# A change to a kernel

A Trainium2 kernel in Tile. Each change is traced through the code before it is run; then its result is given, and at the end why.

## The inputs

From the reference program:

~~~python
D_MODEL = 1024
BATCH = 1
SEQ = 512
DEPTH = 2
D_MIX = D_MODEL
W_GROUP = D_MIX // 4
HEAD_DIM = 64
ROT_DIM = HEAD_DIM // 4
ROPE_THETA = 500000.0
Q_BLOCK = 128
EPS = 1e-6
DSA_HEADS = W_GROUP // HEAD_DIM
IDX_HEADS = 8
IDX_DIM = 32
IDX_ROT = IDX_DIM // 4
DSA_TOPK = 256
NSA_HEADS = W_GROUP // HEAD_DIM
CMP_LEN = 32
CMP_STRIDE = 16
SLC_BLOCK = 64
SLC_TOPN = 16
WINDOW = 512
CONV_WIDTH = 3
POOL_GROUPS = 4
POOL_WINDOWS = (2, 4, 8, 16)
POOL_CH = W_GROUP // POOL_GROUPS
D_IN = sum(w for _, w in IN_SPLITS)
kernel_name = "hybrid_parallel_dsa_nsa_conv_pool"
take_rows = jax.vmap(lambda a, i: a[i])
_drawn_inputs = setup_inputs
def setup_inputs(seed: int = 0) -> dict:
    key = jax.random.key(seed)
    ks = jax.random.split(key, 11)
    f32 = jnp.float32
    x = jax.random.normal(ks[0], (BATCH, SEQ, D_MODEL), f32)
    norm_w = 1.0 + 0.1 * jax.random.normal(ks[1], (DEPTH, D_MODEL), f32)
    w_in = jax.random.normal(ks[2], (DEPTH, D_MODEL, D_IN), f32) * D_MODEL ** -0.5
    w_out = jax.random.normal(ks[3], (DEPTH, D_MIX, D_MODEL), f32) * D_MIX ** -0.5
    conv_w = jax.random.normal(ks[4], (DEPTH, CONV_WIDTH, W_GROUP), f32) * CONV_WIDTH ** -0.5
    pe_cmp = 0.02 * jax.random.normal(ks[5], (DEPTH, CMP_LEN, HEAD_DIM), f32)
    w_cmp_k = jax.random.normal(ks[6], (DEPTH, CMP_LEN * HEAD_DIM, HEAD_DIM), f32) * (CMP_LEN * HEAD_DIM) ** -0.5
    w_cmp_v = jax.random.normal(ks[7], (DEPTH, CMP_LEN * HEAD_DIM, HEAD_DIM), f32) * (CMP_LEN * HEAD_DIM) ** -0.5
    pool_w = jax.random.normal(ks[8], (DEPTH, POOL_GROUPS, POOL_CH, POOL_CH), f32) * POOL_CH ** -0.5
    pool_scale = 1.0 + 0.1 * jax.random.normal(ks[9], (DEPTH, W_GROUP), f32)
    final_norm_w = 1.0 + 0.1 * jax.random.normal(ks[10], (D_MODEL,), f32)
    return {"x": x, "norm_w": norm_w, "w_in": w_in, "w_out": w_out, "conv_w": conv_w,
            "pe_cmp": pe_cmp, "w_cmp_k": w_cmp_k, "w_cmp_v": w_cmp_v, "pool_w": pool_w,
            "pool_scale": pool_scale, "final_norm_w": final_norm_w}
def setup_inputs(seed=0):
    import zlib
    import numpy as np
    out = dict(_drawn_inputs(seed))
    spreads = {}
    factors = {'pe_cmp': 8.0}
    for name, (base, spread) in spreads.items():
        noise = np.random.default_rng([zlib.crc32(name.encode()), seed]).standard_normal(out[name].shape)
        drawn = base * np.exp(spread * noise) if base else spread * noise
        out[name] = __import__('jax').numpy.asarray(drawn.astype(out[name].dtype))
    for name, factor in factors.items():
        out[name] = (out[name] * factor).astype(out[name].dtype)
    return out
~~~

## The kernel

This version passes the check below. Parts that the changes do not touch are left out, as marked.

~~~python
import inspect
import re
from contextlib import ExitStack
import numpy as np
import concourse.bass as bass
import concourse.tile as tile
from concourse import mybir
from concourse._compat import with_exitstack
F32 = mybir.dt.float32
F32R = mybir.dt.float32r
BF16 = mybir.dt.bfloat16
AF = mybir.ActivationFunctionType
OP = mybir.AluOpType
AX = mybir.AxisListType
PSUM = bass.MemoryType.PSUM
P = 128
T = 512
NT = T // P
DM = 1024
KC = DM // P
DEPTH = 2
HD = 64
NH = 4
IH = 8
ID = 32
TOPK = 128
BIG = 10
# ... lines 28 to 35 stand in the diff
    def cs(pos, half):
        inv = (500000.0 ** (-np.arange(half) / half)).astype(np.float32)
        ang = (pos.astype(np.float32)[:, None] * inv[None, :]).astype(np.float64)
        c, s = np.cos(ang).astype(np.float32), np.sin(ang).astype(np.float32)
        return np.concatenate([c, c, -s, s], axis=1)
    for i in range(NT):
        pos = i * P + np.arange(P)
        tb[:, TB64 + 32 * i : TB64 + 32 * i + 32] = cs(pos, 8)
        tb[:, TB32 + 16 * i : TB32 + 16 * i + 16] = cs(pos, 4)
    tb[:32, TBC : TBC + 32] = cs(16 * np.arange(32) + 31, 8)
    for j in range(2):
        for h in range(2):
            w = (2, 4, 8, 16)[2 * j + h]
            rows = slice(64 * h, 64 * h + 64)
            tb[rows, TBN + 16 * j : TBN + 16 * j + 16] = 1.0 / np.minimum(np.arange(16) + 1, w)
            tb[rows, TBW + j] = 1.0 / w
    return tb
class View:
# ... lines 54 to 62 left out
    def bitcast(self, dt):
        return self._then(self.idx, "bitcast", (dt,), {})
    def to_broadcast(self, shape):
        return self._then(np.broadcast_to(self.idx, shape), "to_broadcast", (shape,), {})
    def rearrange(self, pattern, **sizes):
        def sides(s):
            return [t.strip("()").split() for t in re.findall(r"\([^)]*\)|\S+", s)]
        left, right = (sides(s) for s in pattern.split("->"))
        dims = {}
        for names, size in zip(left, self.shape):
            known = [sizes.get(n) for n in names]
            rest = size // int(np.prod([k for k in known if k]))
            dims.update((n, k if k else rest if len(names) > 1 else size) for n, k in zip(names, known))
        flat = [n for names in left for n in names]
        a = self.idx.reshape([dims[n] for n in flat])
        a = a.transpose([flat.index(n) for names in right for n in names])
        a = a.reshape([int(np.prod([dims[n] for n in names])) for names in right])
        return self._then(a, "rearrange", (pattern,), sizes)
    def region(self):
        n = self.tile.n
        rows = self.idx.reshape(self.idx.shape[0], -1)
        hit = np.zeros(n, bool)
        hit[rows[0] % n] = True
        return int(rows[0, 0]) // n, int(rows[-1, 0]) // n + 1, int.from_bytes(np.packbits(hit).tobytes(), "big")
# ... lines 87 to 93 left out
class Tile:
# ... lines 95 to 104 left out
    def real(self):
        if self.made is None:
# ... lines 107 to 109 left out
class Place:
    def __init__(self, pool, tag, bufs):
        self.pool, self.tag, self.bufs = pool, tag, bufs
# ... lines 113 to 115 left out
    def safe(self, t):
        for k, y in enumerate(self.waiting):
            if y is t:
                return True
            live = sum(1 for h in self.holds if h is not None and h.last >= y.first)
# ... lines 121 to 123 left out
    def tile(self, shape, dtype, name):
        t = Tile(self, shape, dtype, name)
        return t.view
# ... lines 127 to 139 left out
        self.tape, self.eng, self.real = tape, eng, real
# ... lines 141 to 144 left out
START = {"PE": 0, "DVE": 0, "ACT": 800, "POOL": 750, "SP": 800}
# ... lines 146 to 175 left out
class Tape:
# ... lines 177 to 183 left out
                        (("PE", nc.tensor), ("DVE", nc.vector), ("ACT", nc.scalar), ("POOL", nc.gpsimd),
                         ("SP", nc.sync))}
    def tile(self, pool, shape, dtype, name, tag, bufs=1):
        if tag not in self.places:
            self.places[tag] = Place(pool, tag, bufs)
        return self.places[tag].tile(shape, dtype, name)
    def staged(self, fn):
# ... lines 191 to 206 left out
    def record(self, eng, name, args, kw):
# ... lines 208 to 217 left out
        op.before = {}
# ... lines 219 to 228 left out
        for views, writes in ((op.ins, False), (op.outs, True)):
            for v in views:
                r0, r1, bits = v.region()
# ... lines 232 to 261 left out
    def cost(self, op):
# ... lines 263 to 269 left out
        if op.name == "dma_start":
            run = 4 * int(out.shape[-1] if out is not None else n)
            rows = n * (out.shape[0] if out is not None else P) * 4 // run
# ... lines 273 to 336 left out
    def schedule(self):
# ... lines 338 to 342 left out
        order = []
# ... lines 344 to 379 left out
        while len(order) < len(ops):
# ... lines 381 to 408 left out
            order.append(op)
            stale.add(e)
            for t in op.tiles:
                pl = t.place
                if t.slot is None:
# ... lines 414 to 425 left out
            for o in op.behind:
                o.left -= 1
                o.ready = max(o.ready, s + (occ if e == "PE" else op.dur + OWN[e]) if o.eng == e else s + op.seen + o.late)
# ... lines 429 to 432 left out
        return order
# ... lines 434 to 440 left out
    def play(self):
        order = self.schedule()
        for op in order:
            if op.group:
                op.kw["start"] = op.kw["stop"] = False
        for run, flag in ((order, "start"), (order[::-1], "stop")):
# ... lines 447 to 451 left out
        for op in order:
# ... lines 453 to 457 left out
def trunk(ctx: ExitStack, tc: tile.TileContext, x, norm_w, w_in, w_out, conv_w, pe_cmp, w_cmp_k, w_cmp_v,
          pool_w, pool_scale, final_norm_w, table, out):
    tape = Tape(tc.nc)
    x = x[0]
    out = out[0]
    V, S, G, PE, SP = (tape.engines[e] for e in ("DVE", "ACT", "POOL", "PE", "SP"))
    class Pool:
        def __init__(self, name, bufs, space=bass.MemoryType.SB):
            self.name, self.bufs = name, bufs
            self.real = ctx.enter_context(tc.tile_pool(name=name, bufs=1, space=space))
        def tile(self, shape, dtype, name, tag=None, bufs=None):
            return tape.tile(self, shape, dtype, name, tag or name, bufs or self.bufs)
# ... lines 470 to 472 left out
    wk = Pool("wk", 2)
    sm = Pool("sm", 4)
# ... lines 475 to 477 left out
    def nm(s):
        uid[0] += 1
        return f"{s}_{uid[0]}"
    def bank(tag, bufs):
        return pp.tile([P, 512], F32, name=nm(tag), tag=tag, bufs=bufs)
    def f(ap):
        return ap.bitcast(F32)
    def lo(eng, dst, src, hi):
        eng.tensor_sub(dst, src, f(hi))
    def load_w(src, segs, early=None, start=False):
        n = sum(c for _, c in segs)
        stage = res.tile([P, KC, 384], F32, name=nm("ws"), tag=early) if early else None
        @tape.staged
        def part(h):
            if early:
                st = stage[:, 2 * h : 2 * h + 2, :]
            else:
                st = wp.tile([P, 2, 384], F32, name=nm("st"), tag="st", bufs=4)
            o = 0
            for c0, c in segs:
                SP.dma_start(
                    st[:, :, o : o + c],
                    src[h * 256 : (h + 1) * 256, c0 : c0 + c].rearrange("(k p) c -> p k c", p=P))
                o += c
            if start:
                first_loads(h)
            wh = wp.tile([P, 2, 384], F32R, name=nm("wh"), tag="wh", bufs=6)
            wl = wp.tile([P, 2, 384], F32R, name=nm("wl"), tag="wl", bufs=6)
            S.activation(wh[:, :, :n], st[:, :, :n], AF.Copy)
            for k in range(2):
                lo(V if start and k else G, wl[:, k, :n], st[:, k, :n], wh[:, k, :n])
            return [(wh[:, k, :], wl[:, k, :]) for k in range(2)]
        return Weights(part, 2)
    def load_half(src, b, homes):
        @tape.staged
        def part(k):
            st = wp.tile([P, T], F32, name=nm("st"), tag="st", bufs=4)
            SP.dma_start(st, src[k * P : (k + 1) * P, half(b)])
            hi, lw = homes(k)
            S.activation(hi, st, AF.Copy)
            lo(G, lw, st, hi)
            return [(hi, lw)]
# ... lines 520 to 526 stand in the diff
            rh, rl = (v[:, c0 : c0 + n] for v in w[k])
            st, sp = k == order[0], k == order[-1]
# ... lines 529 to 534 stand in the diff
        for k in range(KC):
            lh, ll = (v[:, c0 : c0 + P] for v in w[k])
            PE.matmul(ps, lh, act[0][:, k, :], start=k == 0, stop=False)
            PE.matmul(ps, lh, act[1][:, k, :], start=False, stop=False)
            PE.matmul(ps, ll, act[0][:, k, :], start=False, stop=k == KC - 1)
        return ps
    def half(b):
        return slice(b * T, (b + 1) * T)
    def x_tile():
        return [wk.tile([P, T], F32, name=nm("x"), tag="big", bufs=BIG) for _ in range(2)]
    @tape.staged
    def load_x(xt, src, i):
        for b in range(2):
            SP.dma_start(xt[b], src[i * P : (i + 1) * P, half(b)])
    @tape.staged
    def load_g(eng, row):
        g = [wk.tile([P, T], F32, name=nm("g"), tag="rl", bufs=2) for _ in range(2)]
        for b in range(2):
# ... lines 553 to 559 stand in the diff
    V.memset(ident, 0.0)
    G.affine_select(ident, ident, pattern=[[-1, P]], compare_op=OP.not_equal, fill=1.0, base=0, channel_multiplier=1)
    @tape.staged
    def warm():
        idle = bank("tr", 3)
        for _ in range(WARM):
            PE.transpose(idle[:, :P], ident, ident)
    warm()
    @tape.staged
    def spread():
        pg = bank("tr", 3)
        PE.transpose(pg[:, 0:KC], g_row, ident[0:KC, 0:KC])
        g_col = res.tile([P, KC], F32, name="g_col", tag="sgb")
        V.tensor_copy(g_col, pg[:, 0:KC])
        g = [bank("s", 2) for _ in range(2)]
        for k in range(KC):
            PE.transpose(g[k // 4][:, k % 4 * P : (k % 4 + 1) * P], g_col[:, k : k + 1].to_broadcast([P, P]), ident)
        return g
    g_first = spread()
    tab = const.tile([P, TBL], F32, name="tab")
    mask = const.tile([P, T], F32, name="mask")
    hide = const.tile([P, P], F32, name="hide")
    cbias = const.tile([P, NT, 32], F32, name="cbias")
# ... lines 583 to 588 left out
        return t[:, :, 0], t
    mhalf = const.tile([P, 1], F32, name="mhalf")
    G.memset(mhalf, -0.5)
    far = const.tile([P, 1], F32, name="far")
    G.memset(far, -NEG)
    cw = const.tile([P, DEPTH, 3, 2], F32, name="cw")
    psc = const.tile([P, DEPTH, 2], F32, name="psc")
    gcol = const.tile([P, DEPTH - 1, KC], F32, name="gcol")
    pw = [const.tile([P, DEPTH, 2, P], F32R, name=f"pw{s}") for s in range(2)]
    e_spread = [const.tile([P, NH, P], F32R, name=f"es{s}") for s in range(2)]
# ... lines 599 to 605 stand in the diff
            G.memset(mask, 0.0)
            G.affine_select(mask[:, 384:], mask[:, 384:], pattern=[[-1, P]], compare_op=OP.is_ge, fill=NEG, base=0,
                            channel_multiplier=1)
    @tape.staged
    def late_constants():
        G.memset(cbias, 0.0)
        G.memset(cval, 1.0)
        G.memset(hide, 0.0)
        G.affine_select(hide, hide, pattern=[[-1, P]], compare_op=OP.is_ge, fill=-NEG, base=0, channel_multiplier=1)
        G.affine_select(cbias, cbias, pattern=[[P, NT], [-16, 32]], compare_op=OP.is_ge, fill=NEG, base=-31,
                        channel_multiplier=1)
        G.affine_select(cval, cval, pattern=[[-16, 32]], compare_op=OP.is_ge, fill=0.0, base=-31, channel_multiplier=1)
        for t_ in guarded:
            G.memset(t_[:, :, 1:2], 1.0e-30)
        for t_ in e_spread:
            for o_ in range(2):
                G.memset(f(t_)[HD * o_ : HD * o_ + HD, 1 - o_ :: 2, :], 0.0)
    @tape.staged
    def channel_constants():
        st = wp.tile([P, DEPTH, 2, P], F32, name=nm("st"), tag="st", bufs=4)
        G.memset(st, 0.0)
        for l in range(DEPTH):
            for j in range(2):
                SP.dma_start(cw[:, l, :, j], conv_w[l, :, j * P : (j + 1) * P].rearrange("t p -> p t"))
                for h in range(2):
                    SP.dma_start(st[64 * h : 64 * h + 64, l, j, 64 * h : 64 * h + 64], pool_w[l, 2 * j + h])
# ... lines 632 to 634 left out
        S.activation(pw[0], st, AF.Copy)
        lo(G, pw[1], st, pw[0])
    def mean_sq(xp, acc, last=True):
        junk = wk.tile([P, T], BF16, name=nm("junk"), tag="acc", bufs=3)
        ss = sm.tile([P, 1], F32, name=nm("ss"), tag="ss", bufs=10)
        if last and acc is not None:
            V.tensor_tensor_reduce(out=junk[:, : xp.shape[-1]], in0=xp, in1=xp, scale=1.0 / DM, scalar=acc, op0=OP.mult,
                                   op1=OP.add, accum_out=ss)
            return ss
        S.activation(junk[:, : xp.shape[-1]], xp, AF.Square, scale=DM**-0.5, accum_out=ss)
# ... lines 645 to 651 stand in the diff
            V.tensor_tensor_reduce(out=junk[b], in0=xt[b], in1=xt[b], scale=1.0 / DM, scalar=part[0] if b else EPS,
                                   op0=OP.mult, op1=OP.add, accum_out=part[b])
        ms = part[1]
        G.tensor_tensor(ms, ms, mhalf, OP.pow)
        y = norm_out()
        @tape.staged
        def quarter(q):
            b, c = q // 2, slice(q % 2 * 256, q % 2 * 256 + 256)
            V.scalar_tensor_tensor(y[b][:, c], xt[b][:, c], ms, g[b][:, c], op0=OP.mult, op1=OP.mult)
            ps = bank("tr", 3)
            for j in range(2):
# ... lines 663 to 669 stand in the diff
            quarter(q)
    def norm_out():
        return [wk.tile([P, T], F32, name=nm("xn"), tag=t, bufs=NT) for t in ("qa", "qb")]
    def rms(xt, g, ms=None):
        if ms is None:
            for b in range(2):
                ms = mean_sq(xt[b], ms, False)
        G.tensor_tensor(ms, ms, mhalf, OP.pow)
        y = norm_out()
        for b in range(2):
            if g is None:
                S.activation(y[b], xt[b], AF.Copy, scale=ms)
            else:
                V.scalar_tensor_tensor(y[b], xt[b], ms, g[b], op0=OP.mult, op1=OP.mult)
        return y
    @tape.staged
    def norm_tile(i, xt, g, hT, ms=None, col=None):
        xn = rms(xt, g, ms)
        ts = slice(i * P, (i + 1) * P)
        for b in range(2):
            ps = bank("tr", 3)
            for c in range(4):
                PE.transpose(ps[:, c * P : (c + 1) * P], xn[b][:, c * P : (c + 1) * P], ident)
            p3 = ps.rearrange("p (c t) -> p c t", c=4)
            if col is not None:
                V.tensor_mul(p3, p3, col[:, 4 * b : 4 * b + 4, None].to_broadcast([P, 4, P]))
            S.activation(hT[0][:, 4 * b : 4 * b + 4, ts], p3, AF.Copy)
# ... lines 697 to 703 stand in the diff
        eng.tensor_mul(t1, z[:, :, 0:r], bc(0, r))
        eng.tensor_mul(t2[:, :, 0:half], z[:, :, half:r], bc(r, half))
        eng.tensor_mul(t2[:, :, half:r], z[:, :, 0:half], bc(r + half, half))
        eng.tensor_add(z[:, :, 0:r], t1, t2)
    def pipeline(tasks, depth=4):
        active = []
        more = True
        while more or active:
            if more and len(active) < depth:
                t = next(tasks, None)
                if t is None:
                    more = False
                else:
                    active.append(t)
            active = [t for t in active if next(t, t) is not t]
# ... lines 719 to 725 stand in the diff
        win = w_in[l]
        def tk(i):
            return slice(i * P, (i + 1) * P)
# ... lines 729 to 746 stand in the diff
                q = qiT[j // 2][:, j % 2, :, :]
                r = slice(ID * j, ID * j + ID)
                S.activation(q[0:ID], p3[r], AF.Copy)
                S.activation(q[ID : 2 * ID], p3[r], AF.Copy)
                lo(V, q[2 * ID : 3 * ID], p3[r], q[0:ID])
            yield
            n = P * (i + 1)
            a = wk.tile([P, T], F32, name=nm("acc"), tag="acc", bufs=3)
            acc[i] = a
            for h in range(IH):
                ps = bank("s", 2)
                PE.matmul(ps[:, :n], qiT[h % 4 // 2][0:96, h % 2, h // 4, :], kiT[:, :n], start=True, stop=True)
                S.activation(ps[:, :n], ps[:, :n], AF.Relu)
                V.scalar_tensor_tensor(a[:, :n], ps[:, :n], wi[i][:, h : h + 1],
                                       a[:, :n] if h else mask[:, T - n :], op0=OP.mult, op1=OP.add)
                if h == 3:
                    yield
        @tape.staged
        def topk(i):
            n = P * (i + 1)
            a = acc[i][:, :n]
            m8 = sm.tile([P, 8], F32, name=nm("m8"), tag="m8", bufs=2)
# ... lines 769 to 771 left out
            S.activation(a, a, AF.Relu, scale=1.0e-8, bias=far)
        qT = {}
        kTA = [res.tile([P, T], F32R, name=nm("kTA"), tag=f"kTA{s}") for s in range(2)]
        vA = res.tile([P, NT, P], F32R, name=nm("vA"), tag="vA")
        kTB = [res.tile([P, 2, 32 + T], F32R, name=nm("kTB"), tag=f"kTB{s}") for s in range(2)]
        vB = res.tile([P, NT, 2, P], F32R, name=nm("vB"), tag="vB")
        gate = {}
        def stack_q(m, i, pq):
            q = wk.tile([P, NH, P], F32R, name=nm("q" + m), tag="q" + m, bufs=NT)
            p3 = pq[:, 0 : 2 * P].rearrange("p (a t) -> p a t", a=2)
            for e in range(2):
                r, o = slice(HD * e, HD * e + HD), slice(HD - HD * e, P - HD * e)
                S.activation(q[r, e::2, :], p3[r], AF.Copy)
# ... lines 785 to 817 stand in the diff
            ps = bank("mm", 2)
            lin_tok(ps, hT, i, w, 0, 268)
            yield
            kv = ps[:, 0:256].rearrange("p (b s d) -> p b s d", b=2, s=2)
            z = wk.tile([P, P], F32, name=nm("z"), tag="ph", bufs=3)
            S.activation(z.rearrange("p (b d) -> p b d", b=2), kv[:, :, 0, :], AF.Copy)
            S.activation(vB[:, i, :, 0:HD], kv[:, :, 1, :], AF.Copy)
            lo(V, vB[:, i, :, HD:P], kv[:, :, 1, :], vB[:, i, :, 0:HD])
            gt = sm.tile([P, NH, 3], F32, name=nm("gt"), tag="gt", bufs=NT)
            S.activation(gt.rearrange("p h b -> p (h b)"), ps[:, 256:268], AF.Tanh, scale=0.5)
            G.tensor_scalar(gt, gt, 1.0, 0.5, op0=OP.add, op1=OP.mult)
            gate[i] = gt
            rope(G, z.rearrange("p (h d) -> p h d", d=HD), 2, 8, tab[:, TB64 + 32 * i : TB64 + 32 * i + 32])
            yield
            pk = bank("tr", 3)
            PE.transpose(pk[:, 0:P], z, ident)
            kh, kl = (kTB[s][:, :, 32 + i * P : 32 + (i + 1) * P] for s in range(2))
            for b in range(2):
                r, o = slice(HD * b, HD * b + HD), slice(HD - HD * b, P - HD * b)
                for rows in (r, o):
                    S.activation(kh[rows, b, :], pk[r, 0:P], AF.Copy)
                for rows in (r, o):
                    lo(V, kl[rows, b, :], pk[r, 0:P], kh[r, b, :])
# ... lines 841 to 853 stand in the diff
            for a in range(2):
                PE.transpose(pq[:, a * P : (a + 1) * P], z[:, a * P : (a + 1) * P], ident)
            stack_q("b", i, pq)
        kcT = [kTB[s][:, 1, 0:32] for s in range(2)]
        for s in range(2):
            G.memset(f(kTB[s][:, 0, 0:32]), 0.0)
        vc = res.tile([P, P], F32R, name=nm("vc"), tag="vc")
        @tape.staged
        def compress(w):
            ps = lin_ch(hT, w, 0)
            pe = sm.tile([P, 16], F32, name=nm("pe"), tag="pe", bufs=1)
            for s in range(2):
                SP.dma_start(pe[HD * s : HD * s + HD], pe_cmp[l, 16 * s : 16 * s + 16, :].rearrange("t d -> d t"))
            us = []
            for s in range(2):
                u = wk.tile([P, T], F32, name=nm("u"), tag="cd", bufs=4)
                r = ps[HD * s : HD * s + HD, :]
                S.activation(u[0:HD, :], r, AF.Copy)
                S.activation(u[HD:P, 0:496], r[:, 16:512], AF.Copy)
                G.memset(u[HD:P, 496:512], 0.0)
                u3 = u.rearrange("p (n t) -> p n t", t=16)
                G.tensor_add(u3, u3, pe[:, None, :].to_broadcast([P, 32, 16]))
                us.append(u)
            return us
        @tape.staged
        def compressed(us):
            wts = []
            for q in range(2):
                for wsrc in (w_cmp_k, w_cmp_v):
                    wt = wp.tile([P, 8, HD], F32, name=nm("st"), tag="st", bufs=4)
                    for b in range(2):
                        r0 = b * 1024 + q * 512
                        SP.dma_start(wt[HD * b : HD * b + HD],
                                     wsrc[l, r0 : r0 + 512, :].rearrange("(t d) e -> d t e", d=HD))
                    wts.append(wt)
            pc = bank("tr", 3)
            before = None
            for t in range(16):
                for s in range(2):
                    op = PE.matmul(pc[32 * s : 32 * s + 32, 0:HD], us[s][:, t::16], wts[2 * (t // 8) + s][:, t % 8, :],
# ... lines 894 to 897 left out
            z = wk.tile([32, 2, HD], F32, name=nm("zc"), tag="om", bufs=1)
            S.activation(z, pc[0:32, None, 0:HD].to_broadcast([32, 2, HD]), AF.Copy)
            S.activation(vc[32:HD, 0:HD], pc[32:HD, 0:HD], AF.Copy)
            lo(V, vc[32:HD, HD:P], pc[32:HD, 0:HD], vc[32:HD, 0:HD])
            S.activation(vc[0:32], f(vc[32:HD]), AF.Copy)
            S.activation(vc[HD:P], f(vc[0:HD]), AF.Copy)
            rope(G, z, 2, 8, tab[0:32, TBC : TBC + 32], rows=32)
            pk = bank("tr", 3)
            PE.transpose(pk[:, 0:32], z.rearrange("p a d -> p (a d)"), ident[0:32, 0:32])
            S.activation(kcT[0], pk[:, 0:32], AF.Copy)
            lo(V, kcT[1], pk[:, 0:32], kcT[0])
        sg = {}
        @tape.staged
        def gates(m, j, w, c0):
            ps = lin_ch(hT, w, c0)
            if j == 0:
                sg[m] = res.tile([P, 2, T], F32, name=nm("sg"), tag="sg" + m)
            S.activation(sg[m][:, j, :], ps, AF.Tanh, scale=0.5)
            V.scalar_tensor_tensor(sg[m][:, j, :], sg[m][:, j, :], 1.0, ps, op0=OP.add, op1=OP.mult)
        @tape.staged
        def probs(m, i, kT, bias, gcol, cmp=None, sc=None):
# ... lines 919 to 922 left out
            big = [wk.tile([P, per, T // per], F32, name=nm("pb"), tag="big", bufs=BIG) for _ in range(NH // per)]
            pb = [big[h // per][:, h % per, :n] for h in range(NH)]
            mn = sm.tile([P, NH], F32, name=nm("mn"), tag="mn")
            rs, rg = sums()
            @tape.staged
            def head(h):
                p = pb[h]
                ps = bank("s", 2)
                PE.matmul(ps[:, : c + n], qT[m, i][:, h, :], kT[0][:, : c + n], start=True, stop=False)
                PE.matmul(ps[:, : c + n], qT[m, i][:, h, :], kT[1][:, : c + n], start=False, stop=True)
                if sc is not None:
                    o = sc[:, 32 * h : 32 * h + 32]
                    PE.matmul(o, qT[m, i][:, h, :], kcT[0], start=True, stop=False)
                    PE.matmul(o, qT[m, i][:, h, :], kcT[1], start=False, stop=True)
                if cmp:
                    cmp(h, ps[:, 0:32])
                V.tensor_tensor_reduce(out=p, in0=ps[:, c : c + n], in1=bias, scale=-0.125 if gcol else 0.125, scalar=3.0e38,
                                       op0=OP.add, op1=OP.min, accum_out=mn[:, h : h + 1])
                S.activation(p, p, AF.Exp, scale=-1.0, bias=mn[:, h : h + 1], accum_out=rs[:, h : h + 1])
            for h in range(NH):
                head(h)
            rs = sm.tile([P, NH], F32, name=nm("rs"), tag="rs")
            inverse(rs, rg)
            for h in range(NH):
                p = pb[h]
                if gcol is None:
                    G.tensor_scalar(p, p, rs[:, h : h + 1], 0.0, op0=OP.mult, op1=OP.add)
                else:
                    G.tensor_scalar(p, p, rs[:, h : h + 1], gate[i][:, h, gcol : gcol + 1], op0=OP.mult, op1=OP.mult)
            return pb
        @tape.staged
        def probs_joint(cmp):
            pb = [[], []]
            mn = [sm.tile([P, NH], F32, name=nm("mn"), tag="mn") for _ in range(2)]
            both = [sums() for _ in range(2)]
            rs = [r for r, _ in both]
            for b in range(2):
                big = [wk.tile([P, 2, T // 2], F32, name=nm("pb"), tag="big", bufs=BIG) for _ in range(2)]
                pb[b] = [big[h // 2][:, h % 2, :P] for h in range(NH)]
            @tape.staged
            def head(h):
                ps = bank("s", 2)
                p3 = ps[:, 0:320].rearrange("p (b n) -> p b n", b=2)
                PE.matmul(p3, qT["b", 0][:, h, :], kTB[0][:, :, 0:160], start=True, stop=False)
                PE.matmul(p3, qT["b", 0][:, h, :], kTB[1][:, :, 0:160], start=False, stop=True)
# ... lines 968 to 988 left out
        def pv(po, pb, i, vt, first, last):
            @tape.staged
            def keys(k):
# ... lines 992 to 994 left out
                ph = wk.tile([P, T], F32R, name=nm("ph"), tag="ph", bufs=3)
# ... lines 996 to 1021 left out
        def att_b(i):
# ... lines 1023 to 1025 left out
            mx = sm.tile([P, NH], F32, name=nm("mx"), tag="mx", bufs=2)
            @tape.staged
            def cmp(h, sc):
                V.tensor_add(e[:, h, :], sc, cbias[:, i, :])
            po = bank("pv", 1)
            if i == 0:
                pb = probs_joint(cmp)
                pv(po, pb[1], i, lambda k: vB[:, k, 1, :], True, False)
                cmp_probs(i, e, mx)
                pv(po, pb[0], i, lambda k: vB[:, k, 0, :], False, False)
# ... lines 1036 to 1039 left out
            sc = None if joint else bank("tr", 3)
            pb = probs("b", i, [k[:, 1, 0 if joint else 32 :] for k in kTB], mask[:, T - n :], 2,
                       cmp if joint else None, sc)
            if not joint:
                V.tensor_add(e, sc[:, 0:P].rearrange("p (h n) -> p h n", h=NH),
                             cbias[:, i, None, :].to_broadcast([P, NH, 32]))
            pv(po, pb, i, lambda k: vB[:, k, 1, :], True, False)
            cmp_probs(i, e, mx)
            att_rest(i, e, es, po)
        @tape.staged
        def cmp_probs(i, e, mx):
            V.tensor_reduce(mx, e, axis=AX.X, op=OP.max)
            G.tensor_sub(e, e, mx[:, :, None].to_broadcast([P, NH, 32]))
            S.activation(e, e, AF.Exp, scale=0.125)
            if i == 0:
                G.tensor_mul(e, e, cval[:, None, :].to_broadcast([P, NH, 32]))
            rs, rg = sums()
            V.tensor_reduce(rs, e, axis=AX.X, op=OP.add)
            inverse(mx, rg)
            G.tensor_mul(mx, mx, gate[i][:, :, 0])
            G.tensor_mul(e, e, mx[:, :, None].to_broadcast([P, NH, 32]))
        def att_rest(i, e, es, po):
            n = P * (i + 1)
            pb = probs("b", i, [k[:, 0, 32:] for k in kTB], mask[:, T - n :], 1)
            pv(po, pb, i, lambda k: vB[:, k, 0, :], False, False)
            cmp_pv(i, e, es, po)
            finish("b", i, po, 2)
        @tape.staged
        def cmp_pv(i, e, es, po):
            el = wk.tile([P, NH, 2, 32], F32, name=nm("el"), tag="om", bufs=1)
            S.activation(el[:, :, 0, :].bitcast(F32R), e, AF.Copy)
            G.tensor_sub(el[:, :, 1, :], e, el[:, :, 0, :])
            pt = bank("tr", 3)
            for c in range(2):
                PE.transpose(pt[:, c * P : (c + 1) * P], el[:, 2 * c : 2 * c + 2].rearrange("p h s n -> p (h s n)"), ident)
            p3 = pt[:, 0 : 2 * P].rearrange("p (c t) -> p c t", c=2)
            for o in range(2):
                r = slice(HD * o, HD * o + HD)
                S.activation(es[r, o::2, :], p3[r], AF.Copy)
            PE.matmul(po, vc, es.rearrange("p h t -> p (h t)"), start=False, stop=True)
        def cd(s="cd"):
            return wk.tile([P, T], F32, name=nm(s), tag="cd", bufs=4)
        def mixed(c, y):
            S.activation(mT[0][:, c, :], y, AF.Copy)
            lo(V, mT[1][:, c, :], y, mT[0][:, c, :])
        def silu2(ps, t, y):
            S.activation(t, ps, AF.Tanh, scale=0.5)
            V.scalar_tensor_tensor(y, t, 1.0, ps, op0=OP.add, op1=OP.mult)
        y_c = {}
        @tape.staged
        def conv(j, w):
            pb = lin_ch(hT, w, 0)
            b = cd()
            S.activation(b, pb, AF.Copy, scale=0.5)
            p = lin_ch(hT, w, P)
            u = cd()
            S.activation(u, p, AF.Copy)
            p = lin_ch(hT, w, 2 * P)
            V.tensor_mul(p, u, p)
            y = cd()
            S.activation(y, p, AF.Copy, scale=cw[:, l, 2, j : j + 1])
            V.scalar_tensor_tensor(y[:, 1:], p[:, : T - 1], cw[:, l, 1, j : j + 1], y[:, 1:], op0=OP.mult, op1=OP.add)
            yp = bank("tr", 3)
            S.activation(yp[:, 0:2], y[:, 0:2], AF.Copy)
            V.scalar_tensor_tensor(yp[:, 2:], p[:, : T - 2], cw[:, l, 0, j : j + 1], y[:, 2:], op0=OP.mult, op1=OP.add)
            V.tensor_mul(b, yp, b)
            y_c[j] = b
        @tape.staged
        def conv_gate_pool(j, w):
            ps = lin_ch(hT, w, 0)
# ... lines 1110 to 1113 left out
            ps = lin_ch(hT, w, P)
            u, a, b = cd(), cd(), cd()
            S.activation(u, ps, AF.Copy, scale=0.5)
# ... lines 1117 to 1119 left out
            al, up, dn = slice(0, P), slice(HD, P), slice(0, HD)
            shift_add(a, u, 1, al)
            if j == 0:
                shift_add(b, a, 2, up)
            else:
                shift_add(b, a, 2, al)
                shift_add(a, b, 4, al)
                shift_add(b, a, 8, up)
            pb = bank("tr", 3)
            S.activation(pb[dn], a[dn], AF.Copy)
            S.activation(pb[up], b[up], AF.Copy)
            V.tensor_mul(pb[:, 0:16], pb[:, 0:16], tab[:, TBN + 16 * j : TBN + 16 * j + 16])
            V.tensor_sub(pb[:, 0:16], pb[:, 0:16], u[:, 0:16])
            V.scalar_tensor_tensor(pb[:, 16:], pb[:, 16:], tab[:, TBW + j : TBW + j + 1], u[:, 16:], op0=OP.mult,
                                   op1=OP.subtract)
            ah, al_ = (wk.tile([P, T], F32R, name=nm("ap"), tag="cd", bufs=4) for _ in range(2))
            S.activation(ah, pb, AF.Copy)
            lo(V, al_, pb, ah)
            ps = lin_ch(hT, w, 2 * P)
            silu2(ps, b, b)
            pm = bank("tr", 3)
            PE.matmul(pm, pw[0][:, l, j, :], ah, start=True, stop=False)
            PE.matmul(pm, pw[0][:, l, j, :], al_, start=False, stop=False)
# ... lines 1143 to 1165 stand in the diff
        mT += [res.tile([P, KC, T], F32R, name=nm("mT"), tag=f"mT{s}") for s in range(2)]
        w = load_w(win, [(B_KC, P), (A_GATE, 256)])
        cmp_in = compress(w)
        gates("a", 0, w, P)
        gates("a", 1, w, 2 * P)
        compressed(cmp_in)
        if l == 0:
            channel_constants()
        w = load_w(win, [(B_GATE, 256)])
        gates("b", 0, w, 0)
# ... lines 1176 to 1185 left out
        w = load_w(win, [(C_B, P), (C_B + 256, P), (C_B + 512, P)])
        conv(0, w)
        att_a(2)
        w = load_w(win, [(C_B + P, P), (C_B + P + 256, P), (C_B + P + 512, P)])
        conv(1, w)
        w = load_w(win, [(C_GATE + P, P), (C_GATE + P + 256, P), (C_GATE + P + 512, P)])
        conv_gate_pool(1, w)
        w = load_w(win, [(C_GATE, P), (C_GATE + 256, P), (C_GATE + 512, P)])
        conv_gate_pool(0, w)
        att_a(3)
        xn = [x_tile() for _ in range(NT)]
        for i in range(NT):
            load_x(xn[i], xsrc, i)
        ms = [None] * NT
        fin = l + 1 == DEPTH
        g = load_g(SP, final_norm_w[None, :]) if fin else None
        y = [norm_out() if fin else None for _ in range(NT)]
        @tape.staged
        def out_tile(i, w, b):
            n = T // 2 if fin and b and i == NT - 1 else T
            for c in range(0, T, n):
                ps = bank("mm", 2)
                lin_tok(ps, mT, i, w, c, n, KORD)
# ... lines 1209 to 1215 left out
        @tape.staged
        def store(i):
# ... lines 1218 to 1221 left out
            G.tensor_tensor(ms[i], ms[i], mhalf, OP.pow)
            V.tensor_scalar(y[i][0], y[i][0], ms[i], None, op0=OP.mult)
            SP.dma_start(out[i * P : (i + 1) * P, half(0)], y[i][0])
            S.activation(y[i][1], y[i][1], AF.Copy, scale=ms[i])
            S.dma_start(out[i * P : (i + 1) * P, half(1)], y[i][1])
        def home(pool, tag, bufs=1):
            return pool.tile([P, T], F32R, name=nm("w"), tag=tag, bufs=bufs)
        def homes_0(k):
            if k in KORD[6:]:
                return home(wk, "cd", 4), home(wk, "cd", 4)
            return home(wp, "wh", 6), home(wp, "wl", 6)
        spare = {}
        def homes_1(k):
# ... lines 1235 to 1239 left out
            if j < 4:
                return [home(res, t) for t in (("kTA0", "kTA1"), ("vA", "kiT"))[j - 2]]
            return home(wp, "wh", 6), home(wp, "wl", 6)
        for b, homes in enumerate((homes_0, homes_1)):
            w = load_half(w_out[l], b, homes)
            if b and not fin:
                w_next = first_group(l + 1)
                hT_next = new_hT()
            for i in range(NT):
                out_tile(i, w, b)
                if b:
                    store(i)
                    if i and not fin:
                        norm_tile(i - 1, xn[i - 1], None, hT_next, ms[i - 1], gcol[:, l, :])
        if not fin:
            norm_tile(NT - 1, xn[NT - 1], None, hT_next, ms[NT - 1], gcol[:, l, :])
# ... lines 1256 to 1265 stand in the diff
    with tc.manual_schedule():
        tape.play()
_INS = ["x", "norm_w", "w_in", "w_out", "conv_w", "pe_cmp", "w_cmp_k", "w_cmp_v", "pool_w", "pool_scale",
        "final_norm_w"]
_OUTS = [((1, 512, 1024), "float32")]
def kernel(**inputs):
    import concourse.bacc as _bacc
    from concourse.bass_utils import run_bass_kernel_spmd as _run
    nc = _bacc.Bacc("TRN2", target_bir_lowering=False, num_devices=1, dynamic_dma_scratch_size=1024)
# ... lines 1275 to 1287 left out
~~~

## The check

Each version is built for the chip and then run in the instruction-level simulator with its race detector on. The run must end, and the outputs must be finite and agree with the reference within bounds. A version can fail by a data race, a semaphore race, a deadlock, NaN or inf, wrong values, a read of memory that it has not written, or a refusal by the build. The simulator fills memory that was never written with NaN and refuses most reads of bytes that still belong to an earlier tile. Tile gives a tile its slot at its first write; tiles of one tag take their slots in the order in which the code first writes them, while other ready work may be reordered; a deadlock over slots is found when the kernel is built.

## Change 1, to the kernel above

~~~diff
--- before.py
+++ after.py
@@ -28,8 +28,9 @@
 WARM = 40
 NEG = -1.0e30
 MARK = -3.0e38
+FIRST = (1, 2, 0, 3)
 EPS = 1.0e-6
-A_Q, A_V, A_QI, A_KI, A_GATE, B_Q, B_KC, B_KS, B_GATE, C_B, C_GATE = 0, 320, 384, 640, 680, 936, 1192, 1320, 1588, 1844, 2612
+A_Q, A_QI, A_GATE, B_Q, B_KC, B_KS, B_GATE, C_B, C_GATE = 0, 384, 680, 936, 1192, 1320, 1588, 1844, 2612
 TB64, TB32, TBC, TBN, TBW, TBL = 0, 128, 192, 224, 256, 258
 def shape_table():
     tb = np.zeros((P, TBL), np.float32)
@@ -520,7 +521,7 @@
         return Weights(part, 1)
     KORD = (4, 5, 6, 7, 0, 1, 2, 3)
     @tape.staged
-    def lin_tok(ps, act, i, w, c0, n, order=range(KC)):
+    def lin_tok(ps, act, i, w, c0, n, order=range(KC), beside=(None,)):
         ts = slice(i * P, (i + 1) * P)
         order = list(order)
         for k in order:
@@ -529,6 +530,13 @@
             PE.matmul(ps[:, :n], act[0][:, k, ts], rh, start=st, stop=False)
             PE.matmul(ps[:, :n], act[0][:, k, ts], rl, start=False, stop=False)
             PE.matmul(ps[:, :n], act[1][:, k, ts], rh, start=False, stop=sp)
+            if beside[0] is not None:
+                w2, c2, n2 = beside
+                rh, rl = (v[:, c2 : c2 + n2] for v in w2[k])
+                o = ps[:, n : n + n2]
+                PE.matmul(o, act[0][:, k, ts], rh, start=st, stop=False)
+                PE.matmul(o, act[0][:, k, ts], rl, start=False, stop=False)
+                PE.matmul(o, act[1][:, k, ts], rh, start=False, stop=sp)
     @tape.staged
     def lin_ch(act, w, c0):
         ps = bank("mm", 2)
@@ -553,7 +561,7 @@
             eng.dma_start(g[b], row[:, half(b)].to_broadcast([P, T]))
         return g
     xt0 = [x_tile() for _ in range(NT)]
-    load_x(xt0[0], x, 0)
+    load_x(xt0[FIRST[0]], x, FIRST[0])
     g_row = res.tile([KC, P], F32, name="g_row", tag="sga")
     S.dma_start(g_row, norm_w[0].rearrange("(k p) -> k p", p=P))
     ident = const.tile([P, P], F32, name="ident")
@@ -599,7 +607,7 @@
     x1d = dp.tile([T, DM], F32, name="x1d")
     def first_loads(h):
         if h:
-            load_x(xt0[h], x, h)
+            load_x(xt0[FIRST[h]], x, FIRST[h])
         if h == 1:
             SP.dma_start(tab, table)
         if h == 3:
@@ -645,7 +653,7 @@
         G.tensor_scalar(ss, ss, 1.0, EPS if acc is None else acc, op0=OP.mult, op1=OP.add)
         return ss
     @tape.staged
-    def norm_first(xt, g, hT):
+    def norm_first(i, xt, g, hT):
         part = [sm.tile([P, 1], F32, name=nm("ss"), tag="ss", bufs=10) for _ in range(2)]
         junk = [wk.tile([P, T], BF16, name=nm("junk"), tag="acc", bufs=3) for _ in range(2)]
         for b in range(2):
@@ -663,7 +671,7 @@
                 o = c.start + j * P
                 PE.transpose(ps[:, j * P : (j + 1) * P], y[b][:, o : o + P], ident)
             p3 = ps[:, 0:256].rearrange("p (c t) -> p c t", c=2)
-            hi, lw = (h[:, 2 * q : 2 * q + 2, 0:P] for h in hT)
+            hi, lw = (h[:, 2 * q : 2 * q + 2, i * P : (i + 1) * P] for h in hT)
             S.activation(hi, p3, AF.Copy)
             lo(V, lw, p3, hi)
         for q in range(4):
@@ -697,7 +705,7 @@
             lo(V, hT[1][:, 4 * b : 4 * b + 4, ts], p3, hT[0][:, 4 * b : 4 * b + 4, ts])
     def rope(eng, z, n, half, tb, rows=P):
         r = 2 * half
-        t1, t2 = (sm.tile([P, 80], F32, name=nm(t), tag=t, bufs=2) for t in ("r1", "r2"))
+        t1, t2 = (sm.tile([P, 96], F32, name=nm(t), tag=t, bufs=2) for t in ("r1", "r2"))
         t1, t2 = (t[:rows, : n * r].rearrange("p (n r) -> p n r", r=r) for t in (t1, t2))
         def bc(a, m):
             return tb[:, a : a + m][:, None, :].to_broadcast([rows, n, m])
@@ -719,7 +727,7 @@
     def new_hT():
         return [res.tile([P, KC, T], F32R, name=nm("hT"), tag=f"hT{s}") for s in range(2)]
     def first_group(l):
-        return load_w(w_in[l], [(A_Q, 320), (A_KI, 40)], start=l == 0)
+        return load_w(w_in[l], [(A_QI, 296)], start=l == 0)
     def layer(l, hT, w_first, norm):
         xsrc = x if l == 0 else x1d
         mT = []
@@ -729,18 +737,32 @@
         kiT = res.tile([96, T], F32R, name=nm("kiT"), tag="kiT")
         wi = {}
         acc = {}
+        def index_key(z):
+            kk = z[:, ID : 4 * ID]
+            hi = kk.bitcast(F32R)
+            S.activation(hi.rearrange("p (a d) -> p a d", d=ID)[:, 0::2, :],
+                         z[:, None, 0:ID].to_broadcast([P, 2, ID]), AF.Copy)
+            G.tensor_sub(kk[:, ID : 2 * ID], z[:, 0:ID], kk[:, 0:ID])
+            return kk
+        def index_rope(z, n, i):
+            rope(G, z.rearrange("p (h d) -> p h d", d=ID), n, 4, tab[:, TB32 + 16 * i : TB32 + 16 * i + 16])
         @tape.staged
         def group_idx(i, w):
             ps = bank("mm", 2)
-            lin_tok(ps, hT, i, w, 0, 256)
+            lin_tok(ps, hT, i, w, 0, 296)
             yield
-            z = wk.tile([P, 256], F32, name=nm("z"), tag="ph", bufs=3)
-            S.activation(z, ps[:, :256], AF.Copy)
-            rope(G, z.rearrange("p (h d) -> p h d", d=ID), IH, 4, tab[:, TB32 + 16 * i : TB32 + 16 * i + 16])
+            z = wk.tile([P, 384], F32, name=nm("z"), tag="ph", bufs=3)
+            S.activation(z[:, 0:288], ps[:, 0:288], AF.Copy)
+            wi[i] = sm.tile([P, IH], F32, name=nm("wi"), tag="wi")
+            V.tensor_scalar(wi[i], ps[:, 288:296], 1.0 / 16.0, None, op0=OP.mult)
+            index_rope(z[:, 0:288], IH + 1, i)
+            kk = index_key(z[:, 256:384])
             yield
             pq = bank("tr", 3)
+            PE.transpose(pq[0:96, 2 * P : 3 * P], kk, ident)
             for c in range(2):
                 PE.transpose(pq[:, c * P : (c + 1) * P], z[:, c * P : (c + 1) * P], ident)
+            S.activation(kiT[:, tk(i)], pq[0:96, 2 * P : 3 * P], AF.Copy)
             p3 = pq[:, 0 : 2 * P].rearrange("p (c t) -> p c t", c=2)
             qiT = [wk.tile([P, 2, 2, P], F32R, name=nm("qiT"), tag="big", bufs=BIG) for _ in range(2)]
             for j in range(4):
@@ -785,33 +807,31 @@
                 lo(V, q[o, e::2, :], p3[r], q[r, e::2, :])
             qT[m, i] = q
         @tape.staged
-        def group_a(i, w):
+        def group_a(i, w, w_key):
             ps = bank("mm", 2)
-            lin_tok(ps, hT, i, w, 0, 360)
+            lin_tok(ps, hT, i, w, 0, 384, beside=(w_key, 256, ID))
             yield
             z = wk.tile([P, 384], F32, name=nm("z"), tag="ph", bufs=3)
-            zk = sm.tile([P, 1, ID], F32, name=nm("zk"), tag="zk", bufs=2)
-            S.activation(zk[:, 0, :], ps[:, 320:352], AF.Copy)
             S.activation(z[:, 0:320], ps[:, 0:320], AF.Copy)
-            if i:
-                wi[i] = sm.tile([P, IH], F32, name=nm("wi"), tag="wi")
-                V.tensor_scalar(wi[i], ps[:, 352:360], 1.0 / 16.0, None, op0=OP.mult)
-            rope(G, zk, 1, 4, tab[:, TB32 + 16 * i : TB32 + 16 * i + 16])
-            S.activation(z[:, 320:352].bitcast(F32R), zk[:, 0, :], AF.Copy)
-            G.tensor_sub(z[:, 352:384], zk[:, 0, :], z[:, 320:352])
-            rope(G, z[:, 0:320].rearrange("p (h d) -> p h d", d=HD), 5, 8, tab[:, TB64 + 32 * i : TB64 + 32 * i + 32])
+            S.activation(z[:, 320:384], ps[:, 256:320], AF.Copy)
+            S.activation(vA[:, i, 0:HD], ps[:, 320:384], AF.Copy)
+            lo(V, vA[:, i, HD:P], ps[:, 320:384], vA[:, i, 0:HD])
+            if i == 0:
+                zk = wk.tile([P, 4 * ID], F32, name=nm("z"), tag="ph", bufs=3)
+                S.activation(zk[:, 0:ID], ps[:, 384 : 384 + ID], AF.Copy)
+                index_rope(zk[:, 0:ID], 1, i)
+                kk = index_key(zk)
+            rope(G, z.rearrange("p (h d) -> p h d", d=HD), 6, 8, tab[:, TB64 + 32 * i : TB64 + 32 * i + 32])
             yield
             pq = bank("tr", 3)
+            if i == 0:
+                PE.transpose(pq[0:96, 3 * P :], kk, ident)
+                S.activation(kiT[:, tk(i)], pq[0:96, 3 * P :], AF.Copy)
             for a in range(3):
                 PE.transpose(pq[:, a * P : (a + 1) * P], z[:, a * P : (a + 1) * P], ident)
-            dn, up = slice(0, HD), slice(HD, P)
-            S.activation(kiT[64:96, tk(i)], pq[64:96, 2 * P : 3 * P], AF.Copy)
-            S.activation(kiT[dn, tk(i)], pq[up, 2 * P : 3 * P], AF.Copy)
-            for rows in (dn, up):
-                S.activation(kTA[0][rows, tk(i)], pq[dn, 2 * P : 3 * P], AF.Copy, scale=-1.0)
-            for rows in (dn, up):
-                V.scalar_tensor_tensor(kTA[1][rows, tk(i)], pq[dn, 2 * P : 3 * P], -1.0, f(kTA[0][dn, tk(i)]), op0=OP.mult,
-                                       op1=OP.subtract)
+            S.activation(kTA[0][:, tk(i)], pq[:, 2 * P : 3 * P], AF.Copy, scale=-1.0)
+            V.scalar_tensor_tensor(kTA[1][:, tk(i)], pq[:, 2 * P : 3 * P], -1.0, f(kTA[0][:, tk(i)]), op0=OP.mult,
+                                   op1=OP.subtract)
             stack_q("a", i, pq)
         @tape.staged
         def group_bk(i, w):
@@ -841,13 +861,11 @@
         @tape.staged
         def group_bq(i, w):
             ps = bank("mm", 2)
-            lin_tok(ps, hT, i, w, 0, 320)
+            lin_tok(ps, hT, i, w, 0, 256)
             yield
-            S.activation(vA[:, i, 0:HD], ps[:, 256:320], AF.Copy)
-            lo(V, vA[:, i, HD:P], ps[:, 256:320], vA[:, i, 0:HD])
-            z = wk.tile([P, 384], F32, name=nm("z"), tag="ph", bufs=3)
-            S.activation(z[:, 0:256], ps[:, 0:256], AF.Copy)
-            rope(G, z[:, 0:256].rearrange("p (h d) -> p h d", d=HD), 4, 8,
+            z = wk.tile([P, 256], F32, name=nm("z"), tag="ph", bufs=3)
+            S.activation(z, ps[:, 0:256], AF.Copy)
+            rope(G, z.rearrange("p (h d) -> p h d", d=HD), 4, 8,
                  tab[:, TB64 + 32 * i : TB64 + 32 * i + 32])
             yield
             pq = bank("tr", 3)
@@ -1143,23 +1161,24 @@
             PE.matmul(pm, pw[1][:, l, j, :], ah, start=False, stop=True)
             V.scalar_tensor_tensor(pm, pm, psc[:, l, j : j + 1], b, op0=OP.mult, op1=OP.mult)
             mixed(6 + j, pm)
-        def norm_a(i, w):
+        def norm_then(i, task):
             if norm:
                 norm(i)
                 yield
-            yield from group_a(i, w)
+            yield from task
         def projections():
-            for i in range(NT):
-                yield norm_a(i, w_first)
-            w = load_w(win, [(A_QI, 256)], early=None if l else "mT0")
+            for i in (1, 2, 3):
+                yield norm_then(i, group_idx(i, w_first))
+            w = load_w(win, [(A_Q, 384)], early=None if l else "mT0")
+            yield norm_then(0, group_a(0, w, w_first))
             for i in range(1, NT):
-                yield group_idx(i, w)
+                yield group_a(i, w, None)
             w = load_w(win, [(B_KS, 268)], early=None if l else "mT1")
             for i in range(NT):
                 yield group_bk(i, w)
             if l == 0:
                 late_constants()
-            w = load_w(win, [(B_Q, 256), (A_V, HD)])
+            w = load_w(win, [(B_Q, 256)])
             for i in range(NT):
                 yield group_bq(i, w)
         pipeline(projections())
@@ -1256,10 +1275,10 @@
             return hT_next, w_next, None
     hT0 = new_hT()
     def first_norm(i):
-        if i:
+        if i != FIRST[0]:
             norm_tile(i, xt0[i], g_first, hT0)
         else:
-            norm_first(xt0[0], g_first, hT0)
+            norm_first(i, xt0[i], g_first, hT0)
     st = hT0, first_group(0), first_norm
     for l in range(DEPTH):
         st = layer(l, *st)
~~~

### Trace

Step 1. The diff, hunk by hunk.
- H1 adds `FIRST = (1, 2, 0, 3)` and drops `A_V` and `A_KI`.
- H2 gives `lin_tok` a `beside` triple, a second product into `ps[:, n : n + n2]` of the same PSUM tile.
- H3 and H4 load the x tiles in `FIRST` order.
- H5 and H6 give `norm_first` an index, so it writes hT columns `i * P : (i + 1) * P`.
- H7 widens the rope scratch from 80 to 96.
- H8 makes the first weight group `(A_QI, 296)`.
- H9 makes `group_idx` form the index key and `wi`, and write `kiT[:, tk(i)]`.
- H10 makes `group_a` do q, k and v (384 columns). For i == 0 it also forms the index key with `w_key`.
- H11 narrows `group_bq` to 256.
- H12 reorders the tasks: idx 1, 2, 3, then a 0, then a 1, 2, 3.
- H13 makes `first_norm` test `FIRST[0]`.

Step 2. Columns. `A_QI` = 384, and 384 + 296 = 680 = `A_GATE`. The group therefore holds 256 index-query columns, 32 key columns (old `A_KI` = 640) and 8 weights at 672, which is local 288. `ps[:, 288:296]` reads those 8. `(A_Q, 384)` covers q 0..255, k 256..319 and v 320..383, matching old `A_V` = 320. The staging tile is 384 wide. For the key, `beside=(w_key, 256, ID)` takes local columns 256..287. The columns agree.

Step 3. x loads against norms. `load_x(xt0[1])` comes first, and `norm_first(1, ...)` is used for i == 1. `first_loads` at h = 1, 2, 3 loads tiles 2, 0, 3 when `group_idx(1)` walks its weights. The norms of 2, 3 and 0 are traced in that same trip or later. `tab` arrives at h == 1, and the rope runs afterwards. Closed by `load_x(xt0[FIRST[h]], x, FIRST[h])`.

Step 4. Rope scratch. `group_a` uses n = 6, r = 16, so 96 of 96. `group_idx` uses n = 9, r = 8, so 72. Both fit `sm.tile([P, 96]`.

Step 5. Key layout. `index_key` takes a 128-wide view with the key in columns 0..31 and kk in 32..127. Blocks 0 and 2 get the rounded value through `[:, 0::2, :]`, and block 1 gets the difference. After the transpose, kiT rows are hi, lo, hi. The removed code made rows 0..63 from hi, lo and rows 64..95 from hi, so the layout is the same. All 96 columns of kk are written before `PE.transpose(pq[0:96, 2 * P : 3 * P], kk, ident)`. The Pool engine touches only SBUF here.

Step 6. kTA. `z[:, 320:384]` copies k again, so the transposed block holds k in both halves. One 128-partition copy with scale -1.0 replaces two half copies. The low part is (-k) minus hi, with a single PSUM input. Equal to the former result.

Step 7. Weight slots. `wh` and `wl` have 6 buffers, and a load uses 4. `group_a(0)` still reads `w_first` while `w` loads. New parts 0 and 1 take the two free slots. Part 2 is first written at k = 4, after the last reads of `w_first` part 0 at k = 0 and 1. Part 3 at k = 6 follows the reads of part 1 at k = 2 and 3. No cycle appears.

Step 8. `beside` and the written bits. In one bank, the 384-column group issues three matmuls at k = 0. The 32-column group then begins with `start=st` true. The Trainium skill's PSUM page says a `first_mm` matmul clears the bits of the whole bank over the quadrants written, so the first group's k = 1 products would overwrite its k = 0 sum. However, `play` sets `op.kw["start"] = op.kw["stop"] = False` on grouped ops and reassigns the flags in left-out lines 447 to 451. How a group is keyed is not printed, so this stays open as a possible wrong value.

Step 9. Who writes kiT before each read? The scoring part of `group_idx` reads `kiT[:, :n]` with n = 128 * (i + 1), which starts at column 0 whatever i is. Columns 0..127 belong to tile 0 and are written only by `group_a(0)`, in `S.activation(kiT[:, tk(i)], pq[0:96, 3 * P :], AF.Copy)`.

Name the segments between yields. For `group_idx`: A projection, B key, C transposes and kiT, D heads 0 to 3, E heads 4 to 7. For `group_a(0)`: A projection, B rope, C transposes and kiT. In layer 0 a norm segment N precedes each. `pipeline` admits one task per trip up to depth 4, then advances each active task in list order:
- Trip 1: t1 N.
- Trip 2: t1 A, t2 N.
- Trip 3: t1 B, t2 A, t3 N.
- Trip 4: t1 C, t2 B, t3 A, t0 N.
- Trip 5: t1 D, t2 C, t3 B, t0 A.
- Trip 6: t1 E, t2 D, t3 C, t0 B.
- Trip 7: t2 E, t3 D, then the admitted tasks with t0 C after t3.

Segment D of t1, in trip 5, records `PE.matmul(ps[:, :n], ..., kiT[:, :n], ...)` with n = 256. At that point only columns 128..255 (t1 C) exist. Columns 0..127 are first written in trip 7. The heads of t2 (trip 6) and the first heads of t3 (trip 7, ahead of t0 in the list) read the same missing columns.

Step 10. Could the scheduler repair that? The tape forms edges from recorded accesses, `for views, writes in ((op.ins, False), (op.outs, True))`, in the order of recording. A read recorded before a write can only make the write wait behind it. The left-out body of `staged` cannot be inspected, but the printed pipeline relies on `next(t, t)` advancing one segment at a time. In the old order every `group_a` preceded `group_idx(1)` in the task list, and four `group_a` tasks advanced ahead of it, so tile 0's columns were in place. The new order removes that.

Step 11. Layer 1. With `norm` None the N segments vanish. t1 D falls in trip 4, where t0 is only at A. The kiT tile is new in that layer, so columns 0..127 are again not its own yet.

Step 12. Weighing. The kiT read is met on every schedule, early in layer 0: matmuls take 128 columns that nothing has written, which the simulator holds as NaN. Any NaN downstream is a consequence of that read. The bank-sharing of step 8 is only possible, and `group_a(0)` is recorded to finish after those reads begin. The forecast is a failure by a read of never-written memory.

Verdict before the run: it reads memory that it has not written, or goes out of bounds (chance of passing: 6 in 100).

### Result

The version read memory that it had not written, or went out of bounds.

~~~text
RuntimeError: Attempt to read data for sbuf tensor kiT_15_501 (id: 109) accessed memory that's partially uninitialized
~~~

## Trying a fix

Step 9 found it: kiT_15_501 is the index-key tile, partially uninitialized because columns 0..127 lack `group_a(0)`'s write when `group_idx(1)` scores 256 columns. Scoring must be recorded after that write, so it becomes a separate task queued behind the `group_a` tasks.

~~~diff
--- before.py
+++ after.py
@@ -738,4 +738,5 @@
         wi = {}
         acc = {}
+        qi = {}
         def index_key(z):
             kk = z[:, ID : 4 * ID]
@@ -772,5 +773,8 @@
                 S.activation(q[ID : 2 * ID], p3[r], AF.Copy)
                 lo(V, q[2 * ID : 3 * ID], p3[r], q[0:ID])
-            yield
+            qi[i] = qiT
+        @tape.staged
+        def scores(i):
+            qiT = qi[i]
             n = P * (i + 1)
             a = wk.tile([P, T], F32, name=nm("acc"), tag="acc", bufs=3)
@@ -1174,4 +1178,6 @@
             for i in range(1, NT):
                 yield group_a(i, w, None)
+            for i in range(1, NT):
+                yield scores(i)
             w = load_w(win, [(B_KS, 268)], early=None if l else "mT1")
             for i in range(NT):
~~~

In layer 0 `group_a(0)` writes kiT in trip 7 and `scores(1)` starts in trip 8; in layer 1 these are trips 6 and 8. Six `qiT` tiles stay live among ten `big` slots. `group_a(1)` now follows closer, so `ph` reaches exactly three live tiles and `mm` two, both within their counts. The main remaining risk is the written-bits question of step 8, which the first run never reached in its values. Chance of passing: 77 in 100.

The patched version stopped with an error in the simulator.

~~~text
RuntimeError: I-563: start=True matmul into mm_91_554 clears the has_written bits of its PSUM bank on partitions 0-127 while an accumulation group is still open there (no stop=True yet): that group's next start=False matmul would overwrite its partial sums instead of accumulating
~~~

### A second try, on top of the first

The kiT error is gone; step 8's fault, which it hid, now shows. The message names an `mm` tile where a start=True matmul finds a group open on partitions 0-127. Among the printed users of `mm`, only `group_a(0)` keeps two groups in one tile: 384 columns from `w` and, through `beside`, 32 columns at `ps[:, n : n + n2]`, interleaved per k. The second start=True clears bits that the first group still needs. The flag reassignment in `play` evidently does not join the two. The key product is given a bank of its own, because perhaps running it later in the same bank leaves the scheduler free to interleave the columns. A `tr` bank fits; a second `mm` bank would exceed two once `group_a(1)` projects. Recording it first keeps all `w_first` reads ahead of the new weights.

~~~diff
--- before.py
+++ after.py
@@ -522,5 +522,5 @@
     KORD = (4, 5, 6, 7, 0, 1, 2, 3)
     @tape.staged
-    def lin_tok(ps, act, i, w, c0, n, order=range(KC), beside=(None,)):
+    def lin_tok(ps, act, i, w, c0, n, order=range(KC)):
         ts = slice(i * P, (i + 1) * P)
         order = list(order)
@@ -531,11 +531,4 @@
             PE.matmul(ps[:, :n], act[0][:, k, ts], rl, start=False, stop=False)
             PE.matmul(ps[:, :n], act[1][:, k, ts], rh, start=False, stop=sp)
-            if beside[0] is not None:
-                w2, c2, n2 = beside
-                rh, rl = (v[:, c2 : c2 + n2] for v in w2[k])
-                o = ps[:, n : n + n2]
-                PE.matmul(o, act[0][:, k, ts], rh, start=st, stop=False)
-                PE.matmul(o, act[0][:, k, ts], rl, start=False, stop=False)
-                PE.matmul(o, act[1][:, k, ts], rh, start=False, stop=sp)
     @tape.staged
     def lin_ch(act, w, c0):
@@ -814,5 +807,8 @@
         def group_a(i, w, w_key):
             ps = bank("mm", 2)
-            lin_tok(ps, hT, i, w, 0, 384, beside=(w_key, 256, ID))
+            if i == 0:
+                pkey = bank("tr", 3)
+                lin_tok(pkey, hT, i, w_key, 256, ID)
+            lin_tok(ps, hT, i, w, 0, 384)
             yield
             z = wk.tile([P, 384], F32, name=nm("z"), tag="ph", bufs=3)
@@ -823,5 +819,5 @@
             if i == 0:
                 zk = wk.tile([P, 4 * ID], F32, name=nm("z"), tag="ph", bufs=3)
-                S.activation(zk[:, 0:ID], ps[:, 384 : 384 + ID], AF.Copy)
+                S.activation(zk[:, 0:ID], pkey[:, 0:ID], AF.Copy)
                 index_rope(zk[:, 0:ID], 1, i)
                 kk = index_key(zk)
~~~

Each projection bank now holds one accumulation group, so no start=True can clear bits of another open group. The key bank is written in the projection segment of `group_a(0)` and read in the next; earlier `tr` tiles are released by reads recorded before it, so three buffers suffice. All reads of `w_first` now precede the first write of the new weights. What remains is a value error or a fault in the parts left out. Chance of passing: 85 in 100.

The patched version passed the check.

The runs confirm both causes. The patched version was not run on a chip. It cures both faults: scoring is recorded after tile 0's key, and two banks replace the shared one. It gives up the per-k `beside` product in the projection's bank and the earlier place of the score heads. No run tested the key-first order alone. That running the key later "leaves the scheduler free to interleave the columns" was a guess at left-out lines.

## Why change 1 failed

The index-score heads read `kiT` from column 0 whatever i is, so tile 0's key must be recorded before any head. That rule comes from the code's order. Before the change, `norm_a` for all NT tiles stood ahead of `group_idx` in the queue. A chip would be harmed too: the matmul would take stale bytes as tile 0's index keys, which corrupts the top-k scores.

The second fault has its rule on the PSUM page of the Trainium skill, which step 8 cites: a start in a bank clears the written bits over the quadrants that it writes, whatever the columns. While a group is open there, its next product overwrites its sum where it should add. Before the change, `group_a` ran one group of 360 columns in its tile, so a single start served q, k, the index key and its weights. On a chip this fault would give wrong sums with no error.

The trace in hindsight. Step 9 decided the first fault. Step 8 decided the second: it left the flags open because lines 447 to 451 are not printed, and the run after the first patch settled that they do not protect a second group in the tile.

Step 7 leaned on the unprinted `Weights`, and step 10 on the unprinted `staged` and edge code. The patched version still rests on these, and its passing run agrees with them without showing their text.

To carry over. When tasks in a recorded software pipeline are reordered, list for each read that spans several tiles (here `kiT[:, :n]`) the task that writes each column block, and count trips to see that each write is recorded before the read. When a product is added beside another, start it only where no other accumulation group is open in the same PSUM bank and quadrants. If two groups must be open there at once, one way that the PSUM page gives is to keep them to disjoint columns and let only the first matmul issued there carry the start.
